# A change to a kernel

A Trainium2 kernel in Tile. Each change is traced through the code before it is run; then its result is given, and at the end why.

## The inputs

From the reference program:

~~~python
D_MODEL = 1024
BATCH = 1
SEQ = 512
DEPTH = 1
D_MIX = D_MODEL
HEAD_DIM = 64
SB_HEADS = 8
SB_WIDTH = SB_HEADS * HEAD_DIM
SG_HEADS = 8
SG_WIDTH = SG_HEADS * HEAD_DIM
D_IN = 3 * SB_WIDTH + 2 * SG_WIDTH
CHUNK = 128
Q_BLOCK = 128
N_GROUPS = 4
EXPERTS_PER_GROUP = 8
TOP_K = 2
D_EXPERT = 512
EPS = 1e-6
kernel_name = "hymba_style_stickbreak_sgmlp_hiermoe"
_drawn_inputs = setup_inputs
def setup_inputs(seed: int = 0) -> dict:
    key = jax.random.key(seed)
    ks = jax.random.split(key, 20)
    f32 = jnp.float32
    nrm = lambda k, shape, s: jax.random.normal(k, shape, f32) * s
    gain = lambda k, shape: 1.0 + 0.02 * jax.random.normal(k, shape, f32)
    L, G, E = DEPTH, N_GROUPS, EXPERTS_PER_GROUP
    return {
        "x": jax.random.normal(ks[0], (BATCH, SEQ, D_MODEL), f32),
        "attn_norm_g": gain(ks[1], (L, D_MODEL)),
        "w_in": nrm(ks[2], (L, D_MODEL, D_IN), D_MODEL ** -0.5),
        "sg_norm_g": gain(ks[3], (L, SG_WIDTH)),
        "w_spatial": nrm(ks[4], (L, SG_HEADS, CHUNK, CHUNK), CHUNK ** -0.5),
        "b_spatial": gain(ks[5], (L, SG_HEADS, CHUNK)),
        "sb_out_norm_g": gain(ks[6], (L, SB_WIDTH)),
        "sg_out_norm_g": gain(ks[7], (L, SG_WIDTH)),
        "w_out": nrm(ks[8], (L, D_MIX, D_MODEL), D_MIX ** -0.5),
        "ffn_norm_g": gain(ks[9], (L, D_MODEL)),
        "w_router_group": nrm(ks[10], (L, D_MODEL, G), D_MODEL ** -0.5),
        "b_router_group": nrm(ks[11], (L, G), 0.01),
        "w_router_expert": nrm(ks[12], (L, G, D_MODEL, E), D_MODEL ** -0.5),
        "b_router_expert": nrm(ks[13], (L, G, E), 0.01),
        "w_gate": nrm(ks[14], (L, G, E, D_MODEL, D_EXPERT), D_MODEL ** -0.5),
        "w_up": nrm(ks[15], (L, G, E, D_MODEL, D_EXPERT), D_MODEL ** -0.5),
        "w_down": nrm(ks[16], (L, G, E, D_EXPERT, D_MODEL), D_EXPERT ** -0.5),
        "final_norm_g": gain(ks[17], (D_MODEL,)),
    }
def setup_inputs(seed=0):
    import zlib
    import numpy as np
    out = dict(_drawn_inputs(seed))
    spreads = {}
    factors = {'sg_norm_g': 5.018,
     'b_spatial': 3.899,
     'sb_out_norm_g': 3.166,
     'sg_out_norm_g': 4.167,
     'ffn_norm_g': 3.012,
     'b_router_group': 4.4,
     'b_router_expert': 4.963,
     'final_norm_g': 2.876}
    for name, (base, spread) in spreads.items():
        noise = np.random.default_rng([zlib.crc32(name.encode()), seed]).standard_normal(out[name].shape)
        drawn = base * np.exp(spread * noise) if base else spread * noise
        out[name] = __import__('jax').numpy.asarray(drawn.astype(out[name].dtype))
    for name, factor in factors.items():
        out[name] = (out[name] * factor).astype(out[name].dtype)
    return out
~~~

## The kernel

This version passes the check below. Parts that the changes do not touch are left out, as marked.

~~~python
from contextlib import ExitStack
import concourse.bass as bass
import concourse.tile as tile
from concourse import mybir
from concourse.masks import make_identity
from concourse._compat import with_exitstack
F32 = mybir.dt.float32
F32R = mybir.dt.float32r
BF = mybir.dt.bfloat16
I32 = mybir.dt.int32
AF = mybir.ActivationFunctionType
OP = mybir.AluOpType
AX = mybir.AxisListType
ET = mybir.EngineType
PS = bass.MemoryType.PSUM
DR = bass.MemoryType.DRAM
P = 128
T = 512
NCH = 4
D = 1024
KD = 8
NH = 8
E = 32
F = 512
EPS = 1e-6
BIG = 1.0e30
SLOTS = 96
SL0 = 48
SL2 = 64
SL1 = SLOTS - SL0
R0 = SLOTS - SL2
PAD = 4096.0
NRB = 2
BUSY = (4, 2, 2, 6)
WARM = 10
LAG = 0
LEAD = 6
LEADT = 10
RPOOL = (1, 3)
PROG = ("qA aA qB f6 aB f2 tA hA lA tB sA f4 uA f2 x IA jA HB lB f1 mA eA f3 sB uB f3 x IB jB mB eB f5 x V f1",
        "qA aA qB aB f4 tA hA lA tB sA x f6 uA f4 IA jA HB lB mA eA f2 sB uB f2 IB jB mB eB f1 x V f2",
        "qA aA qB aB f4 tA hA lA tB sA x f6 uA f4 IA jA HB lB mA eA f2 sB uB f2 IB jB mB eB f1 x V f2",
        "w8 qA aA qB aB f4 tA hA lA tB sA x f6 uA f4 IA jA HB lB mA eA f2 sB uB f2 IB jB mB eB G f2 x V")
F1 = 7
NP = 2
E0 = 0
GUU = (0, 1)
NRC = 0
NSB = 8
NYB = 3
CB = 1
EV = (0, 1)
SPL = (0, 0, 1, 1, 2, 3, 4, 5, 5, 6, 7, 8, 9, 9, 9, 9, 9, 9)
POOLP = ((0, 2), (0, 2), (0,))
@with_exitstack
def layer_kernel(ctx, tc, xr, xT, gT, w_inT, w_inR, sgg, wsT, bsp, sbg, sog, w_out, ffp, ffg, wr, br,
                 w_gate, w_up, w_down, fing, out, dbg=None):
    nc = tc.nc
    dma = nc.sync.dma_start
    def bcast(ap2d, cols):
        return bass.AP(tensor=ap2d.tensor, offset=ap2d.offset, ap=[[0, P], [1, cols]])
    per = ctx.enter_context(tc.tile_pool(name="per", bufs=1))
    split = ctx.enter_context(tc.tile_pool(name="split", bufs=NSB))
    splits = [split] * NSB
    ringa = ctx.enter_context(tc.tile_pool(name="ringa", bufs=2))
    dram = ctx.enter_context(tc.tile_pool(name="dram", bufs=1, space=DR))
    h = per.tile([P, NCH, D], F32, name="h")
    xn_d = dram.tile([T, D], F32, name="xn_d")
    def raw_tile(name, pool=None):
        return (pool or ringa).tile([P, 4096], F32, tag="raw", name=name)
    def next_split():
        splits.append(splits.pop(0))
        return splits[-1]
    def more_splits(n, name, at):
        pool = ctx.enter_context(tc.tile_pool(name=name, bufs=n, side="right"))
        splits[at:at] = [pool] * n
    def split_piece(src, name, pool=False, at=None, later=None):
        if at is None:
            hi, lo = (next_split().tile(list(src.shape), F32R, tag="hi", name=f"{i}_{name}") for i in ("hi", "lo"))
        else:
            hi, lo = (at[0].tile(list(src.shape), F32R, tag=t_, bufs=at[1], name=f"{t_}_{name}")
                      for t_ in ("yh", "yl"))
        nc.scalar.copy(hi, src)
        def low(*i):
            (nc.gpsimd if pool else nc.vector).tensor_tensor(lo[:, *i], src[:, *i], hi[:, *i].bitcast(F32),
                                                             op=OP.subtract)
        if later is None:
            low()
        else:
            later.append(low)
        return hi, lo
    def mm3(ps, l, r, first, last):
        (lh, ll), (rh, rl) = l, r
        nc.tensor.matmul(ps, lh, rh, start=first, stop=False)
        nc.tensor.matmul(ps, lh, rl, start=False, stop=False)
        nc.tensor.matmul(ps, ll, rh, start=False, stop=last)
    fea_s, feb_s, xtp = ExitStack(), ExitStack(), ExitStack()
    fea = fea_s.enter_context(tc.tile_pool(name="fea", bufs=1))
    fec = fea_s.enter_context(tc.tile_pool(name="fec", bufs=1))
    feb = feb_s.enter_context(tc.tile_pool(name="feb", bufs=1))
    xt = xtp.enter_context(tc.tile_pool(name="xtp", bufs=1, side="right")).tile([P, KD, T], F32, name="xt")
    gTs = per.tile([P, KD], F32, name="gTs")
    wqk = [raw_tile("wqk0").rearrange("p (b k c) -> p b k c", b=4, k=KD), None, None]
    wrow = [None, None]
    def load_wT(t_, i):
        dma(wqk[t_][:, i], w_inT[:, t_ * 4 + i])
    begin = ExitStack()
    begin.enter_context(tc.manual_schedule())
    def load_wR(i):
        wrow[i] = raw_tile(f"wr{i}").rearrange("p (k c) -> p k c", k=KD)
        for k in range(0, KD, 2):
            dma(wrow[i][:, k:k + 2], w_inR[:, i, k:k + 2])
    dma(gTs, gT)
    for k in range(KD):
        if k % 2 == 0:
            for i in range(2):
                dma(wqk[0][:, i, k:k + 2], w_inT[:, i, k:k + 2])
        dma(xt[:, k], xT[:, k])
    load_wR(0)
    for c in range(NCH):
        dma(h[:, c], xr[c * P:(c + 1) * P])
    load_wT(0, 2)
    load_wT(0, 3)
    nc.scalar.preload_act_table_set("natural_log_exp_and_others")
    identf = per.tile([P, P], F32, name="identf")
    make_identity(nc, identf)
    jp = feb.tile([P, P], I32, name="jp")
    nc.gpsimd.iota(jp, pattern=[[1, P]], base=0, channel_multiplier=-1)
    mhalf = per.tile([P, NCH], F32, name="mhalf")
    nc.gpsimd.memset(mhalf, -0.5)
    slotf = per.tile([P, P], F32, name="slotf")
    nc.gpsimd.iota(slotf, pattern=[[1, P]], base=0, channel_multiplier=0, allow_small_or_imprecise_dtypes=True)
    second = per.tile([P, 1], F32, name="second")
    sec = feb.tile([P, P], F32, name="sec")
    nc.gpsimd.iota(sec, pattern=[[1, SL2], [0, 2]], base=R0, channel_multiplier=0,
                   allow_small_or_imprecise_dtypes=True)
    tlocf = per.tile([P, 1], F32, name="tlocf")
    nc.gpsimd.iota(tlocf, pattern=[[0, 1]], base=0, channel_multiplier=1, allow_small_or_imprecise_dtypes=True)
    codes = per.tile([P, NCH], F32, name="codes")
    nc.gpsimd.iota(codes, pattern=[[1, NCH]], base=-32, channel_multiplier=0, allow_small_or_imprecise_dtypes=True)
    tokc = per.tile([P, NCH], F32, name="tokc")
    nc.gpsimd.iota(tokc, pattern=[[P, NCH]], base=-int(PAD), channel_multiplier=1, allow_small_or_imprecise_dtypes=True)
    desc = per.tile([P, 32], F32, name="desc")
    nc.gpsimd.iota(desc, pattern=[[-1, 32]], base=32, channel_multiplier=0, allow_small_or_imprecise_dtypes=True)
    def rsqrt(dst, ms, n, add=EPS):
        nc.vector.tensor_scalar(ms, ms, add, None, op0=OP.add)
        nc.gpsimd.tensor_tensor(dst, ms, mhalf[:, :n], op=OP.pow)
    attp, zps = ExitStack(), ExitStack()
    mp = attp.enter_context(tc.tile_pool(name="mp", bufs=2, space=PS))
    zp = zps.enter_context(tc.tile_pool(name="zp", bufs=2, space=PS))
    def busy(pool, tag, n):
        ps = pool.tile([P, 512], F32, tag=tag, name="idle")
        for _ in range(n):
            nc.tensor.matmul(ps[:, :P], identf, identf, start=True, stop=True)
    xhi = fea.tile([P, KD, T], F32R, tag="mh", name="xhi")
    xlo = fea.tile([P, KD, T], F32R, tag="ml", name="xlo")
    def split_T(t_, i, pool=False):
        return split_piece(wqk[t_][:, i], f"w{t_}_{i}", pool)
    def split_pairs(i):
        hi, lo = (next_split().tile([P, KD, P], F32R, tag="hi", name=f"{n}_w0_{i}") for n in ("hi", "lo"))
        def pair(k):
            ks, src = slice(k, k + 2), wqk[0][:, i, k:k + 2]
            nc.scalar.copy(hi[:, ks], src)
            nc.vector.tensor_tensor(lo[:, ks], src, hi[:, ks].bitcast(F32), op=OP.subtract)
        return (hi, lo), pair
    (wq0, wq0_pair), (wk0, wk0_pair) = split_pairs(0), split_pairs(1)
    busy(mp, "mm", WARM)
    zq = zp.tile([P, 3, T], F32, tag="z", name="zq")
    for k in range(KD + LAG):
        if k < KD and k % 2 == 0:
            wq0_pair(k)
            wk0_pair(k)
        if k < KD:
            nc.scalar.activation(xhi[:, k], xt[:, k], AF.Copy, scale=gTs[:, k:k + 1])
            nc.vector.scalar_tensor_tensor(xlo[:, k], xt[:, k], gTs[:, k:k + 1], xhi[:, k].bitcast(F32),
                                           op0=OP.mult, op1=OP.subtract)
            mm3(zq[:, 0], (wq0[0][:, k], wq0[1][:, k]), (xhi[:, k], xlo[:, k]), k == 0, k == KD - 1)
        if k >= LAG:
            kk = k - LAG
            mm3(zq[:, 1], (wk0[0][:, kk], wk0[1][:, kk]), (xhi[:, kk], xlo[:, kk]), kk == 0, kk == KD - 1)
    nc.vector.scalar_tensor_tensor(sec, sec, 1.0, identf, op0=OP.mult, op1=OP.mult, accum_out=second)
    nc.vector.tensor_tensor(second, second, tlocf, op=OP.subtract)
    identb = feb.tile([P, P], BF, name="identb")
    nc.vector.tensor_copy(identb, identf)
    ucum = feb.tile([P, P], F32R, name="ucum")
    nc.vector.tensor_scalar(ucum, jp, 0.0, -1.0, op0=OP.is_le, op1=OP.mult)
    mones = feb.tile([P, P], F32R, name="mones")
    nc.vector.tensor_scalar(mones, jp, 0.0, -1.0, op0=OP.mult, op1=OP.add)
    cmask = feb.tile([P, P], BF, name="cmask")
    nc.vector.tensor_scalar(cmask, jp, 0.0, -BIG, op0=OP.is_le, op1=OP.mult)
    sggs = per.tile([P, NCH], F32, name="sggs")
    sbgs = per.tile([P, NCH], F32, name="sbgs")
    sogs = per.tile([P, NCH], F32, name="sogs")
    for t_, s_ in ((sggs, sgg), (sbgs, sbg), (sogs, sog)):
        dma(t_, s_)
    ms1 = per.tile([P, NCH], F32, name="ms1")
    rs1 = per.tile([P, NCH], F32, name="rs1")
    vgn = feb.tile([P, NCH, 512], F32, name="vgn")
    uT = feb.tile([P, NCH, T], F32, name="uT")
    sbT = feb.tile([P, NCH, T], F32, name="sbT")
    rsB = feb.tile([P, T], F32, name="rsB")
    xtp.close()
    att = ExitStack()
    ap_ = att.enter_context(tc.tile_pool(name="ap", bufs=1, side="right"))
    vr = ap_.tile([P, NCH, 512], F32, name="vr")
    steps, needs, at_step = [], [], [0]
    def add_T(t_, i, evac, lead, pool=False):
        cell, base = {}, len(steps)
        needs.append((base - lead, lambda: cell.update(w=split_T(t_, i, pool))))
        def step(k):
            if k == 0:
                cell["ps"] = mp.tile([P, T], F32, tag="mm", name=f"pT{t_}_{i}")
            w, wl = cell["w"]
            mm3(cell["ps"], (w[:, k], wl[:, k]), (xhi[:, k], xlo[:, k]), k == 0, k == KD - 1)
            if k == KD - 1:
                evac(cell["ps"])
        steps.extend((step, k) for k in range(KD))
    def add_R(i, evac, order, lead, pool):
        cell, base, seen = {}, len(steps), set()
        def split_R(j):
            cell[j] = split_piece(wrow[i][:, 2 * j:2 * j + 2], f"w{i}_{j}", j in pool)
        def step(c, k):
            if k == 0:
                cell["ps", c] = mp.tile([P, 512], F32, tag="mm", name=f"pR{i}_{c}")
            ps, ts_ = cell["ps", c], slice(c * P, (c + 1) * P)
            hi, lo = cell[k // 2]
            mm3(ps, (xhi[:, k, ts_], xlo[:, k, ts_]), (hi[:, k % 2], lo[:, k % 2]), k == 0, k == KD - 1)
            if k == KD - 1:
                evac(c, ps)
        for n, (c, k) in enumerate(order):
            if k // 2 not in seen:
                seen.add(k // 2)
                needs.append((base + n - lead, lambda j=k // 2: split_R(j)))
            steps.append((step, c, k))
    def ahead_of(n):
        while needs and needs[0][0] <= at_step[0] + n:
            needs.pop(0)[1]()
    def fill(n):
        for _ in range(n):
            ahead_of(0)
            f_, *a = steps[at_step[0]]
            at_step[0] += 1
            f_(*a)
    OFF = {0: 0, 1: 512, 3: 896, 2: 1024}
    ZW = 1280
    st, QK = {}, {}
    def evac_qk(hp, nm, ps, scale):
        t = ap_.tile([P, T], F32, tag="qk", bufs=2, name=f"{nm}{hp}")
        nc.vector.scalar_tensor_tensor(t, ps, scale, rsB, op0=OP.mult, op1=OP.mult)
        evacs.append(lambda: parts_qk(hp, nm, t))
    def parts_qk(hp, nm, t):
        st_ = ap_.tile([P, 2, T], F32R, tag=nm + "s", name=f"{nm}s{hp}")
        lo = ap_.tile([P, T], F32R, tag=nm + "l", name=f"{nm}l{hp}") if nm == "q" else None
        halves = slice(0, 64), slice(64, P)
        for r in range(2):
            own, other = halves[r], halves[1 - r]
            nc.scalar.copy(st_[own, r], t[own])
            if nm == "q":
                nc.scalar.copy(st_[other, r], t[own])
            nc.vector.tensor_tensor(st_[other, r] if lo is None else lo[own], t[own], st_[own, r].bitcast(F32),
                                    op=OP.subtract)
        QK[hp, nm] = (st_, lo)
    evacs = []
    def late_evacs():
        while evacs:
            evacs.pop(0)()
    def row_scales():
        for c in range(NCH):
            if c % 2 == 0:
                nc.scalar.activation(vgn[:, 2:4].rearrange("p a b -> p (a b)"), h[:, c], AF.Square,
                                     scale=1.0 / 32.0, accum_out=ms1[:, c:c + 1])
            else:
                nc.vector.scalar_tensor_tensor(vgn[:, 0:2].rearrange("p a b -> p (a b)"), h[:, c], 1.0 / 1024.0,
                                               h[:, c], op0=OP.mult, op1=OP.mult, accum_out=ms1[:, c:c + 1])
        rsqrt(rs1, ms1, NCH)
    def row_scales_T():
        for c in range(NCH):
            nc.tensor.transpose(zq[:, 2, c * P:(c + 1) * P], rs1[:, c:c + 1].to_broadcast([P, P]), identf)
        nc.scalar.copy(rsB, zq[:, 2])
    def att_qk(hd):
        hp, r0 = hd // 2, (hd % 2) * 64
        z = zp.tile([P, 1536], F32, tag="z", name=f"z{hd}")
        (qs, ql), (ks_, _) = QK[hp, "q"], QK[hp, "k"]
        rs_ = slice(r0, r0 + 64)
        for c in range(NCH):
            zc = z[:, OFF[c]:OFF[c] + T - c * P]
            ks = slice(c * P, (c + 1) * P)
            nc.tensor.matmul(zc, ks_[:, hd % 2, ks], qs[:, hd % 2, c * P:], start=c != 3, stop=False,
                             skip_group_check=True)
            nc.tensor.matmul(zc, ks_[rs_, hd % 2, ks], ql[rs_, c * P:], start=False, stop=False,
                             skip_group_check=True)
            nc.tensor.matmul(z[:, OFF[c]:OFF[c] + P], identb, cmask, start=False, stop=True, skip_group_check=True)
        st[hd] = {"z": z, "t": ap_.tile([P, ZW], F32, tag="t", bufs=2, name=f"t{hd}")}
    def att_act(hd):
        z, t = st[hd]["z"][:, :ZW], st[hd]["t"]
        nc.scalar.activation(t, z, AF.Abs)
        nc.scalar.activation(t, t, AF.Exp, scale=-1.0)
        nc.scalar.activation(t, t, AF.Ln, bias=1.0)
    def att_s(hd):
        z, t = st[hd]["z"][:, :ZW], st[hd]["t"]
        nc.vector.scalar_tensor_tensor(t, z, 0.0, t, op0=OP.max, op1=OP.add)
    def att_hi(hd, nm, copy):
        src = st[hd]["t"][:, 0 if nm == "s" else 512:]
        hi = st[hd][nm + "h"] = ap_.tile(list(src.shape), F32R, tag=nm + "h", name=f"{nm}h{hd}")
        copy(hi, src)
    def att_lo(hd, nm):
        src, hi = st[hd]["t"][:, 0 if nm == "s" else 512:], st[hd][nm + "h"]
        lo = st[hd][nm + "l"] = ap_.tile(list(src.shape), F32R, tag=nm + "l", name=f"{nm}l{hd}")
        nc.vector.tensor_tensor(lo, src, hi.bitcast(F32), op=OP.subtract)
    def att_sum(hd):
        t = st[hd]["t"]
        for a, b, n in ((OFF[2] + P, OFF[3], P), (OFF[1] + P, OFF[2], 2 * P)):
            nc.vector.tensor_tensor(t[:, a:a + n], t[:, a:a + n], t[:, b:b + n], op=OP.add)
    def att_cum(hd, lhs, nm, shift):
        z = st[hd]["z"]
        for x in (st[hd][nm + "h"], st[hd][nm + "l"]):
            for c in range(NCH - shift):
                w = T - (c + shift) * P
                src, dst = OFF[c + shift] - shift * 512, OFF[c] + shift * P
                nc.tensor.matmul(z[:, dst:dst + w], lhs, x[:, src:src + w], start=False, stop=False,
                                 skip_group_check=True)
    def att_exp(hd):
        nc.scalar.activation(st[hd]["t"], st[hd]["z"][:, :ZW], AF.Exp)
    def att_av(hp):
        for c in range(NCH):
            o, w = OFF[c], T - c * P
            for r in range(2):
                hd = 2 * hp + r
                nc.tensor.matmul(st[hd]["z"][r * 64:r * 64 + 64, c * P:512], vr[:, c, hd * 64:(hd + 1) * 64],
                                 st[hd]["t"][:, o:o + w], start=c == 0, stop=c == NCH - 1, skip_group_check=True)
        for r in range(2):
            nc.vector.tensor_copy(sbT[r * 64:r * 64 + 64, hp], st[2 * hp + r]["z"][r * 64:r * 64 + 64, :512])
    sqs, rsb = {}, {}
    def branch_sq(b, src, hp):
        if hp == 0:
            sqs[b] = feb.tile([P, T], F32, name=f"sq{b}")
            nc.scalar.activation(sqs[b], src[:, hp], AF.Square)
        else:
            t = feb.tile([P, T], F32, tag="sqt", bufs=2, name=f"sqt{b}_{hp}")
            nc.scalar.activation(t, src[:, hp], AF.Square)
            nc.gpsimd.tensor_tensor(sqs[b], sqs[b], t, op=OP.add)
    def branch_split(b, src, g, hp):
        nc.scalar.activation(mh[:, b * 4 + hp], src[:, hp], AF.Copy, scale=g[:, hp:hp + 1])
        nc.vector.scalar_tensor_tensor(ml[:, b * 4 + hp], src[:, hp], g[:, hp:hp + 1],
                                       mh[:, b * 4 + hp].bitcast(F32), op0=OP.mult, op1=OP.subtract)
    def branch_scale(b):
        pm = mp.tile([P, T], F32, tag="mm", name=f"pm{b}")
        for c in range(NCH):
            nc.tensor.matmul(pm[:, c:c + 1], sqs[b][:, c * P:(c + 1) * P], meanc, start=True, stop=True,
                             skip_group_check=True)
        msb = per.tile([P, NCH], F32, name=f"msb{b}")
        nc.vector.tensor_copy(msb, pm[:, :NCH])
        rsb[b] = per.tile([P, NCH], F32, name=f"rb{b}")
        rsqrt(rsb[b], msb, NCH)
    meanc = per.tile([P, 1], F32, name="meanc")
    nc.vector.memset(meanc, 1.0 / 512.0)
    wst = feb.tile([P, NH, P], F32, name="wst")
    bB = feb.tile([P, NCH, P], F32, name="bB")
    msv = per.tile([P, NCH], F32, name="msv")
    rsv = per.tile([P, NCH], F32, name="rsv")
    held = []
    def ev_vg(c, ps):
        if held is None:
            gelu_vg(c, ps)
        else:
            held.append(lambda: gelu_vg(c, ps))
    def gelu_vg(c, ps):
        nc.scalar.activation(vgn[:, c], ps, AF.Gelu_apprx_tanh, scale=rs1[:, c:c + 1])
        sq_ = feb.tile([P, T], F32, tag="sqt", bufs=2, name=f"sqv{c}")
        nc.scalar.activation(sq_, vgn[:, c], AF.Square, scale=512.0 ** -0.5, accum_out=msv[:, c:c + 1])
        rsqrt(rsv[:, c:c + 1], msv[:, c:c + 1], 1)
        nc.vector.tensor_scalar(vgn[:, c], vgn[:, c], rsv[:, c:c + 1], None, op0=OP.mult)
    def ev_u(hp, ps):
        nc.vector.tensor_tensor(uT[:, hp], ps, rsB, op=OP.mult)
        f_ = lambda: nc.scalar.activation(uT[:, hp], uT[:, hp], AF.Gelu_apprx_tanh)
        if held is None:
            f_()
        else:
            held.append(f_)
    def load_qk(t_):
        wqk[t_] = raw_tile(f"wqk{t_}").rearrange("p (b k c) -> p b k c", b=4, k=KD)
        for i in range(4):
            load_wT(t_, i)
    wo, PW = [None, None], {}
    def load_wo(b):
        wo[b] = raw_tile(f"wo{b}").rearrange("p (k c) -> p k c", k=NCH)
        for n in range(2):
            dma(wo[b][:, :, n * 512:(n + 1) * 512], w_out[b][:, :, n * 512:(n + 1) * 512])
    def split_wo(b, n, i):
        src = wo[b][:, 2 * i:2 * i + 2, n * 512:(n + 1) * 512]
        PW.setdefault((b, n), []).append(split_piece(src, f"o{b}_{n}_{i}"))
    def also(f_, *a):
        needs.append((needs[-1][0], lambda: f_(*a)))
    add_R(0, lambda c, ps: nc.scalar.activation(vr[:, c], ps, AF.Copy, scale=rs1[:, c:c + 1]),
          [(c, k) for j in range(4) for c in (0, 1) for k in (2 * j, 2 * j + 1)]
          + [(c, k) for c in (2, 3) for k in range(KD)], LEAD, RPOOL)
    also(load_wR, 1)
    for hp in range(1, NCH):
        for j, (nm, scale) in enumerate((("q", 0.125), ("k", 1.0))):
            add_T(hp // 2, 2 * (hp % 2) + j, lambda ps, hp=hp, nm=nm, scale=scale: evac_qk(hp, nm, ps, scale),
                  LEAD if (hp, j) == (1, 0) else LEADT, True)
        if hp % 2:
            also(load_qk, hp // 2 + 1)
    for hp in (0, 1):
        add_T(2, hp, lambda ps, hp=hp: ev_u(hp, ps), LEADT, True)
    add_R(1, ev_vg, [(c, k) for c in range(NCH) for k in range(KD)], LEAD, RPOOL)
    also(load_wo, 0)
    for hp in (2, 3):
        add_T(2, hp, lambda ps, hp=hp: ev_u(hp, ps), LEAD if hp == 2 else LEADT, True)
    also(load_wo, 1)
    fill(12)
    row_scales()
    fill(2)
    row_scales_T()
    evac_qk(0, "q", zq[:, 0], 0.125)
    evac_qk(0, "k", zq[:, 1], 1.0)
    fill(2)
    late_evacs()
    fill(F1)
    def both(hp):
        att_av(hp)
        branch_sq(0, sbT, hp)
    ops = {"q": att_qk, "a": att_act, "t": att_s, "s": att_sum, "e": att_exp,
           "h": lambda hd: att_hi(hd, "s", nc.vector.tensor_copy), "H": lambda hd: att_hi(hd, "s", nc.scalar.copy),
           "i": lambda hd: att_hi(hd, "n", nc.vector.tensor_copy), "I": lambda hd: att_hi(hd, "n", nc.scalar.copy),
           "l": lambda hd: att_lo(hd, "s"), "j": lambda hd: att_lo(hd, "n"),
           "u": lambda hd: att_cum(hd, ucum, "s", 0), "m": lambda hd: att_cum(hd, mones, "n", 1)}
    for hp in range(NCH):
        for x in PROG[hp].split():
            if x[0] == "f":
                fill(int(x[1:]))
            elif x == "x":
                late_evacs()
            elif x == "V":
                both(hp)
            elif x[0] == "w":
                ahead_of(int(x[1:]))
            elif x == "G":
                nc.scalar.preload_act_table_set("gelu_apprx_tanh_and_others")
                held, now = None, held
                for f_ in now:
                    f_()
            else:
                ops[x[0]](2 * hp + (x[1] == "B"))
    att.close()
    ringb = ctx.enter_context(tc.tile_pool(name="ringb", bufs=NRB, side="right"))
    more_splits(4, "split2", len(splits))
    keep = ctx.enter_context(tc.tile_pool(name="keep", bufs=1, side="right"))
    tril = feb.tile([P, P], F32, name="tril")
    nc.gpsimd.tensor_scalar(tril, jp, 0.0, None, op0=OP.is_ge)
    dma(wst, wsT)
    nc.gpsimd.tensor_tensor(wst, wst, tril[:, None, :].to_broadcast([P, NH, P]), op=OP.mult)
    for r in range(2):
        dma(bB[r * 64:(r + 1) * 64], bass.AP(tensor=bsp.tensor, offset=bsp.offset + r * P,
                                             ap=[[0, 64], [2 * P, NCH], [1, P]]))
    W = {}
    nraw = [0]
    def load_w(e, i):
        t_ = raw_tile(f"r{e}_{i}", rings[nraw[0] % len(rings)])
        nraw[0] += 1
        n = 4 if (e, i) == (E - 1, 2) else NP if e >= E0 else 1
        for j in range(n):
            js = slice(j * 4096 // n, (j + 1) * 4096 // n)
            dma(t_[:, js], (w_gate, w_up, w_down)[i][e][:, js])
        W.setdefault(e, [None] * 3)[i] = t_
    order = [(0, 0), (0, 1)] + [x for e in range(1, E - 1) for x in ((e, 0), (e - 1, 2), (e, 1))]
    order += [(E - 1, 0), (E - 1, 1), (E - 2, 2), (E - 1, 2)]
    nload = [0]
    def load_next(n=1):
        for x in order[nload[0]:nload[0] + n]:
            load_w(*x)
        nload[0] += n
    rings = [ringb] * NRB + [ringa] * 2
    load_next(NRB)
    wrs = fec.tile([P, KD, 36], F32, name="wrs")
    dma(wrs, wr)
    ffgs = fec.tile([P, KD], F32, name="ffgs")
    dma(ffgs, ffg)
    brB = fec.tile([P, 36], F32, name="brB")
    dma(brB, bcast(br, 36))
    fill(len(steps) - at_step[0] - 10)
    for n, i in ((0, 0), (0, 1), (1, 0)):
        split_wo(0, n, i)
    fill(10)
    nc.scalar.preload_act_table_set("natural_log_exp_and_others")
    mh = fea.tile([P, KD, T], F32R, tag="mh", name="mhi")
    ml = fea.tile([P, KD, T], F32R, tag="ml", name="mlo")
    zps.close()
    wp = ExitStack()
    op_ = wp.enter_context(tc.tile_pool(name="op", bufs=3, space=PS))
    tp = wp.enter_context(tc.tile_pool(name="tp", bufs=1, space=PS))
    rp = wp.enter_context(tc.tile_pool(name="rp", bufs=1, space=PS))
    def wo_mm(ps, b, n, c, *ks):
        ts_ = slice(c * P, (c + 1) * P)
        for k in ks:
            hi, lo = PW[b, n][k // 2]
            mm3(ps, (mh[:, b * 4 + k, ts_], ml[:, b * 4 + k, ts_]), (hi[:, k % 2], lo[:, k % 2]), k == 0, k == 3)
    def wo_add(ps, b, n, c):
        cs = slice(n * 512, (n + 1) * 512)
        nc.vector.scalar_tensor_tensor(h[:, c, cs], ps, rsb[b][:, c:c + 1], h[:, c, cs], op0=OP.mult, op1=OP.add)
    def mix(hp):
        mx = mp.tile([P, T], F32, tag="mm", name=f"mx{hp}")
        for c in range(NCH):
            for r in range(2):
                hd = 2 * hp + r
                nc.tensor.matmul(mx[r * 64:(r + 1) * 64, c * P:(c + 1) * P], vgn[:, c, hd * 64:(hd + 1) * 64],
                                 wst[:, hd], start=True, stop=True, skip_group_check=True)
        tmp = feb.tile([P, T], F32, tag="sqt", bufs=2, name=f"tm{hp}")
        nc.vector.scalar_tensor_tensor(tmp.rearrange("p (c t) -> p c t", c=NCH), mx.rearrange("p (c t) -> p c t", c=NCH),
                                       sggs[:, hp:hp + 1], bB[:, hp, None, :].to_broadcast([P, NCH, P]),
                                       op0=OP.mult, op1=OP.add)
        nc.vector.tensor_tensor(uT[:, hp], uT[:, hp], tmp, op=OP.mult)
    XS, PC, GU, HS, YS, SG, SEL = {}, {}, {}, {}, {}, {}, {}
    def split_w(e, i, *pcs, pool=None, at=None, later=None):
        for pc in pcs:
            src = W[e][i][:, pc * 1024:(pc + 1) * 1024].rearrange("p (a c) -> p a c", a=2)
            PC[e, i, pc] = split_piece(src, f"e{e}_{i}_{pc}", pc in (POOLP[i] if pool is None else pool), at, later)
    early_splits = [(split_wo, 0, 1, 1), (split_wo, 1, 0, 0), (split_wo, 1, 0, 1), (split_wo, 1, 1, 0),
                    (split_wo, 1, 1, 1)]
    early_splits += [(split_w, 0, 0, pc) for pc in range(4)]
    def ahead(u):
        for f_ in early_splits[SPL[u]:SPL[u + 1]]:
            f_[0](*f_[1:])
            if f_ in ((split_wo, 0, 1, 1), (split_w, 0, 0, 0), (split_w, 0, 0, 3)):
                load_next()
# ... lines 526 to 534 left out
    for u in range(8):
        n, c = divmod(u, 4)
        ps = op_.tile([P, 512], F32, tag="o", name=f"o0_{n}_{c}")
# ... lines 538 to 550 left out
    early = ctx.enter_context(tc.tile_pool(name="early", bufs=1, side="right"))
    xg = [early.tile([SLOTS, D], F32, name="xg0")]
    nc.gpsimd.memset(xg[0], 0.0)
    rws = ExitStack()
    rw = rws.enter_context(tc.tile_pool(name="rw", bufs=1))
    ffB = rw.tile([P, KD, P], F32, name="ffB")
    dma(ffB, bcast(ffp, D))
    trib = rw.tile([P, P], BF, name="trib")
    nc.gpsimd.tensor_scalar(trib, slotf, tlocf, None, op0=OP.is_gt)
    onesb = rw.tile([P, P], BF, name="onesb")
    nc.gpsimd.memset(onesb, 1.0)
    def labels(t_, *runs):
        o = 0
        for v, w, m in runs:
            nc.gpsimd.iota(t_[:, o:o + w * m], pattern=[[1, w], [0, m]], base=v, channel_multiplier=0,
                           allow_small_or_imprecise_dtypes=True)
            o += w * m
    lab1 = rw.tile([P, SL1], F32, name="lab1")
    labels(lab1, (SL2, R0, 1), (SL0, SL2 - SL0, 1))
    perm = early.tile([P, 2, P], F32, name="perm")
# ... lines 571 to 574 left out
    lg = rp.tile([P, NCH, 36], F32, name="lg")
    pos_ps = rp.tile([P, 160], F32, name="pos_ps")
    sps = mp.tile([P, 64], F32, tag="mm", name="sps")
    msh = rw.tile([P, 2, NCH], F32, name="msh")
    rs2 = per.tile([P, NCH], F32, name="rs2")
    L = rw.tile([P, NCH, 36], F32, name="L")
    G4 = L[:, :, :4]
    gm = rw.tile([P, NCH], F32, name="gm")
    m1 = rw.tile([P, NCH], F32, name="m1")
    m2 = rw.tile([P, NCH], F32, name="m2")
    oab = keep.tile([P, 2, NCH, 32], BF, name="oab")
    code = rw.tile([P, 2, NCH, 2, 32], BF, name="code")
    soh = rw.tile([P, 2, NCH, SL0], BF, name="soh")
    pos = keep.tile([P, 2, NCH], F32, name="pos")
    hT, xn = {}, {}
    def rt(name, *shape, dt=F32):
        return rw.tile([P, *shape], dt, name=name)
    def tred(o, i, op):
        nc.vector.tensor_reduce(o, i, axis=AX.X, op=op)
    def square(c, n):
        sq_ = rw.tile([P, 512], BF, tag="sq", bufs=1, name=f"rsq{c}_{n}")
        nc.scalar.activation(sq_, h[:, c, n * 512:(n + 1) * 512], AF.Square,
                             scale=1.0 / 32.0, accum_out=msh[:, n, c:c + 1])
        if n == 0:
            nc.vector.tensor_scalar(msh[:, 0, c:c + 1], msh[:, 0, c:c + 1], EPS, None, op0=OP.add)
        else:
            rsqrt(rs2[:, c:c + 1], msh[:, 1, c:c + 1], 1, msh[:, 0, c:c + 1])
    def with_gain(c, n, eng):
        if n == 0:
            xn[c] = rw.tile([P, KD, P], F32, tag="xn", bufs=2, name=f"xn{c}")
        ps_ = slice(n * 64, (n + 1) * 64)
        eng.tensor_tensor(xn[c][:, :, ps_], h[:, c, n * 512:(n + 1) * 512].rearrange("t (p k) -> t k p", k=KD),
                          ffB[:, :, ps_], op=OP.mult)
    def store_xn(c):
        nc.scalar.activation(xn[c], xn[c], AF.Copy, scale=rs2[:, c:c + 1])
        dma(xn_d[c * P:(c + 1) * P], xn[c])
    def turn(c, n):
        pt = tp.tile([P, 512], F32, tag="pt", name=f"pt{c}_{n}")
        for k in range(4):
            kk = n * 4 + k
            nc.tensor.transpose(pt[:, k * P:(k + 1) * P], h[:, c, kk * P:(kk + 1) * P], identf)
        hT[c, n] = rw.tile([P, 4, P], F32, tag="hT", bufs=2, name=f"hT{c}_{n}")
        nc.scalar.copy(hT[c, n], pt.rearrange("p (k t) -> p k t", k=4))
    def logits(c, n):
        for k in range(4):
            nc.tensor.matmul(lg[:, c], hT[c, n][:, k], wrs[:, n * 4 + k], start=n == 0 and k == 0,
                             stop=n == 1 and k == 3, skip_group_check=True)
    def first_max(name, val, mx, n):
        sc = rw.tile([P, n], F32, tag=f"sc{n}", bufs=2, name=name + "_s")
        m = rw.tile([P, 1], F32, tag="fm", bufs=4, name=name + "_m")
        nc.vector.scalar_tensor_tensor(sc, val, mx, desc[:, :n], op0=OP.is_equal, op1=OP.mult)
        yield
        tred(m, sc, OP.max)
        yield
        return sc, m
    def route(c):
# ... lines 631 to 636 left out
        pen = rw.tile([P, 4], F32, tag="pen", bufs=2, name=f"pen{c}")
        nc.vector.tensor_scalar(pen, sc, m, -BIG, op0=OP.not_equal, op1=OP.mult)
        yield
        em = rw.tile([P, 32], F32, tag="em", bufs=2, name=f"em{c}")
# ... lines 641 to 659 left out
    def go(n, *gens):
        for _ in range(n):
            for g in gens:
                next(g, None)
    def pos_mm(c):
        ms = [(trib if cc == c else onesb, oab[:, w, cc]) for cc in range(c + 1) for w in range(2)]
        for i, (l_, r_) in enumerate(ms):
            nc.tensor.matmul(pos_ps[:, c * 32:(c + 1) * 32], l_, r_, start=i == 0, stop=i == len(ms) - 1,
                             skip_group_check=True)
    def positions(c):
        for w in range(2):
            jk = rw.tile([P, 32], F32, tag="jk", bufs=2, name=f"jk{c}_{w}")
            nc.vector.scalar_tensor_tensor(jk, pos_ps[:, c * 32:(c + 1) * 32], 1.0, oab[:, w, c], op0=OP.mult,
                                           op1=OP.mult, accum_out=pos[:, w, c:c + 1])
        nc.vector.tensor_tensor(soh[:, :, c], slotf[:, None, :SL0].to_broadcast([P, 2, SL0]),
                                pos[:, :, c:c + 1].to_broadcast([P, 2, SL0]), op=OP.is_equal)
    def onehot(oh, lab, n, sh):
        nc.vector.tensor_tensor(oh[:, :, :n], lab[:, None, :n].to_broadcast([P, 8, n]),
                                sh.rearrange("p w c -> p (w c)")[:, :, None].to_broadcast([P, 8, n]), op=OP.is_equal)
    def shifted(base, pool, name):
        sh = pool.tile([P, 2, NCH], F32, tag="ssh", bufs=1, name=f"ssh{name}")
        nc.vector.tensor_scalar(sh, pos, float(-base), None, op0=OP.add)
        return sh
    def rows_mm(ps, oh, cs, n):
        for c in cs:
            for w in range(2):
                nc.tensor.matmul(ps[:n], oh[:, w, c], code[:, w, c].rearrange("p a e -> p (a e)"),
                                 start=w == 0 and c == 0, stop=w == 1 and c == NCH - 1, skip_group_check=True)
    def rows(ps, name, n):
        tl = rw.tile([P, 32], F32, tag="stl", bufs=1, name=f"stl{name}")
        nc.vector.tensor_scalar(tl[:n], ps[:n, :32], PAD, None, op0=OP.add)
        gi = keep.tile([P, 32], I32, name=f"gi{name}")
        nc.vector.scalar_tensor_tensor(gi[:n], ps[:n, 32:], 128.0, tl[:n], op0=OP.mult, op1=OP.add)
        return gi
    R = [route(c) for c in range(NCH)]
    for u in range(9):
        c, n = divmod(u, 2)
        pc, pn = divmod(u - 1, 2)
        if u < 8:
            ps = op_.tile([P, 512], F32, tag="o", name=f"o1_{n}_{c}")
# ... lines 700 to 737 left out
    ge = keep.tile([P, NCH, 4], F32, name="ge")
    rr = keep.tile([P, NCH], F32, name="rr")
# ... lines 740 to 748 left out
    for c in range(NCH):
        for w in range(2):
            nc.tensor.matmul(pos_ps[:, 128:160], onesb, oab[:, w, c], start=c == 0 and w == 0,
                             stop=c == NCH - 1 and w == 1, skip_group_check=True)
    GI = [rows(sps, "a", SL0)]
    def gather(e, part):
        n, o = ((SL0, SL1), (SL1, 0))[part]
        gi = GI[part]
        nc.gpsimd.indirect_dma_start(out=xg[e % 2][o:o + n], out_offset=None, in_=xn_d,
                                     in_offset=bass.IndirectOffsetOnAxis(ap=gi[:n, e:e + 1], axis=0),
                                     bounds_check=T - 1, oob_is_err=False)
    counts = {}
    def count(e, en):
        if (e, en) not in counts:
            counts[e, en] = nc.values_load(cnt[:1, e:e + 1], engines=[en], min_val=0, max_val=T)
        return counts[e, en]
    def over(e):
        with tc.If(count(e, ET.Pool) > SL0):
            gather(e, 1)
    gather(0, 0)
    cnt = keep.tile([P, 33], I32, name="cnt")
    nc.vector.tensor_copy(cnt[:, :32], pos_ps[:, 128:160])
    gb = tp.tile([P, 64], F32, tag="pt", name="spsb")
# ... lines 772 to 775 left out
    busy(op_, "o", BUSY[3])
    GI.append(rows(gb, "b", SL1))
    over(0)
    cmx = rt("cmx", 1)
    tred(cmx, pos_ps[:, 128:160], OP.max)
    two = keep.tile([P, 32], F32, name="two")
    nc.vector.tensor_scalar(two, pos_ps[:, 128:160], float(SL2), None, op0=OP.is_le)
    nc.vector.tensor_copy(cnt[:, 32:33], cmx)
    rsel = keep.tile([P, 32], F32, name="rsel")
# ... lines 785 to 789 left out
    late = ctx.enter_context(tc.tile_pool(name="late", bufs=1))
    xg.append(late.tile([SLOTS, D], F32, name="xg1"))
# ... lines 792 to 795 left out
    mo = ctx.enter_context(tc.tile_pool(name="mo", bufs=1))
    def tokens(name):
        t_ = mo.tile([P, T], mybir.dt.int16, tag="tokf", name="tokf" + name)
        nc.gpsimd.iota(t_, pattern=[[1, T]], base=0, channel_multiplier=0)
        return t_
    def weights(name):
        gs, den = (mo.tile([P, NCH], F32, tag=t_, name=t_ + name) for t_ in ("gs", "den"))
        cw = mo.tile([P, 2, NCH], F32, tag="cw", name="cw" + name)
        cf = mo.tile([P, 8, 2, 32], F32, tag="oh", bufs=2, name="cf" + name)
# ... lines 805 to 813 left out
    def slot_tables(ps, oh, cf):
        for i in range(8):
            nc.tensor.matmul(ps, oh[i], cf[:, i].rearrange("p a e -> p (a e)"), start=i == 0, stop=i == 7)
    psg = ctx.enter_context(tc.tile_pool(name="psg", bufs=2, space=PS))
    psm = ctx.enter_context(tc.tile_pool(name="psm", bufs=6, space=PS))
    def bank(name, *shape):
        return psm.tile([P, *shape], F32, tag="m", name=name)
    S2 = 2 * SLOTS
    def blocks(t_, k):
        return t_[:, :k * S2].rearrange("p (k s a) -> p k s a", k=k, a=2)
    def parts(xs, x):
        nc.scalar.copy(xs[:, :, :, 0], x)
        nc.vector.tensor_tensor(xs[:, :, :, 1], x, xs[:, :, :, 0].bitcast(F32), op=OP.subtract)
    xs2 = [mo.tile([P, KD * S2 + 2 * R0], F32R, name=f"xs_{i}") for i in range(2)]
    hs1 = mo.tile([P, 4 * S2 + 2 * R0], F32R, name="hs")
    for t_ in (*xs2, hs1):
        nc.scalar.activation(t_[:, -2 * R0:], identf[:, :2 * R0], AF.Copy, scale=0.0)
    def prep(e):
        xs = xs2[e % 2]
        for n in range(2):
            px = bank(f"px{e}_{n}", 4, SLOTS)
            for k in range(4):
                kk = 4 * n + k
                nc.tensor.transpose(px[:, k], xg[e % 2][:, kk * P:(kk + 1) * P], identf[:SLOTS, :SLOTS])
            ks = slice(4 * n, 4 * n + 4)
            parts(blocks(xs, KD)[:, ks], px)
        XS[e] = xs
        SEL[e] = mo.tile([P, SLOTS], F32, tag="sel", bufs=2, name=f"sel{e}")
        nc.vector.tensor_scalar(SEL[e], slotf[:, :SLOTS], rsel[:, e:e + 1], None, op0=OP.is_equal)
# ... lines 843 to 855 left out
    def gate_up(e, i):
        ps = GU[e, i] = psg.tile([P, F], F32, tag="gu", name=f"gu{e}_{i}")
        product(e, [(XS[e], k, PC[e, i, k // 2][0][:, k % 2], PC[e, i, k // 2][1][:, k % 2], ps)
                    for k in range(KD)], [k == 0 for k in range(KD)], [k == KD - 1 for k in range(KD)])
    def evac(e, i, eng=None, pool=None):
        SG[e, i] = (pool or mo).tile([P, 4, P], F32, tag="hi" if pool else "sg", name=f"sg{e}_{i}")
        (nc.scalar.copy, nc.vector.tensor_copy)[EV[i] if eng is None else eng](
            SG[e, i], GU[e, i].rearrange("s (p j) -> s j p", j=4))
    def turned(e, i):
        ft = bank(f"ft{e}_{i}", 4, SLOTS)
        for j in range(4):
            nc.tensor.matmul(ft[:, j], SG[e, i][:, j], SEL[e], start=True, stop=True, skip_group_check=True)
        return ft
    def act_gate(e):
        g = mo.tile([P, 4, SLOTS], F32, tag="g", name=f"g{e}")
        nc.scalar.activation(g, turned(e, 0), AF.Silu)
        SG[e] = g
    def gated(e):
        nc.vector.tensor_tensor(SG[e], turned(e, 1), SG[e], op=OP.mult)
    def act_up(e, hs=None):
        gated(e)
        HS[e] = hs1 if hs is None else hs
        parts(blocks(HS[e], 4), SG[e])
    def down(e):
        YS[e] = [bank(f"y{e}_{n}", 512) for n in range(2)]
        b = [(j, n) for j in range(4) for n in range(2)]
        product(e, [(HS[e], j, PC[e, 2, j][0][:, n], PC[e, 2, j][1][:, n], YS[e][n]) for j, n in b],
                [j == 0 for j, _ in b], [j == 3 for j, _ in b])
    def results(e, ph=None, pl=None, tag=None):
        if tag is None:
            yh = mo.tile([P, D], F32R, tag="yh", bufs=NYB, name=f"yh{e}")
            yl = mo.tile([P, D], F32R, tag="yl", bufs=NYB, name=f"yl{e}")
        else:
            yh, yl = ph.tile([P, D], F32R, tag=tag, name=f"yh{e}"), pl.tile([P, D], F32R, tag=tag, name=f"yl{e}")
        for n in range(2):
            cs = slice(n * 512, (n + 1) * 512)
            nc.scalar.activation(yh[:, cs], YS[e][n], AF.Copy, scale=tab[:, 1, e:e + 1])
            nc.vector.scalar_tensor_tensor(yl[:, cs], YS[e][n], tab[:, 1, e:e + 1], yh[:, cs].bitcast(F32),
                                           op0=OP.mult, op1=OP.subtract)
        YS[e] = (yh, yl)
    OHT = {}
    def target(e, at=None):
        OHT[e] = mo.tile([P, T], F32R, tag="oh", bufs=2, name=f"oh{e}") if at is None else at
        (nc.vector if at is None else nc.gpsimd).tensor_scalar(OHT[e], tokf, tab[:, 0, e:e + 1], None, op0=OP.is_equal)
    def add_rows(ps, e, u, first, last):
        (yh, yl), oh = YS[e], OHT[e]
        c, n = divmod(u, 2)
        for i, y in enumerate((yh, yl)):
            nc.tensor.matmul(ps, oh[:, c * P:(c + 1) * P], y[:, n * 512:(n + 1) * 512], start=first and i == 0,
                             stop=last and i == 1)
    def into_h(ps, u):
        c, n = divmod(u, 2)
        cs = slice(n * 512, (n + 1) * 512)
        nc.vector.tensor_tensor(h[:, c, cs], ps, h[:, c, cs], op=OP.add)
    def combine(es, *units):
        for u in units:
            ps = bank(f"cb{es[0]}_{u}", 512)
            for e in es:
                add_rows(ps, e, u, e == es[0], e == es[-1])
            into_h(ps, u)
    tab = keep.tile([P, 2, 32], F32, name="tab")
    def tables():
        tabd = mo.tile([P, 2, 32], F32, name="tabd")
        cf = weights("t")
        ohf = mo.tile([P, 8, SLOTS], F32, tag="yh", bufs=NYB, name="ohf")
# ... lines 921 to 936 left out
    EN = [ET.PE, ET.Activation, ET.DVE, ET.Pool, ET.SP]
    def big(e, nm, gi, tf, tok):
        def tl(name, *shape):
            return mo.tile([P, *shape], F32, tag="yh", bufs=NYB, name=name + nm)
        def weights_of(i):
            for j in range(4):
                w = mo.tile([P, 1024], F32, tag="yl", bufs=NYB, name=f"w2{nm}_{i}_{j}")
                dma(w, (w_gate, w_up, w_down)[i][e][:, j * 1024:(j + 1) * 1024])
                yield j, w
# ... lines 946 to 951 left out
        for n in range(2):
            px = bank(f"p2{nm}_{n}", 4, P)
            for k in range(4):
                kk = 4 * n + k
# ... lines 956 to 958 left out
        for i in range(2):
            ps = bank(f"g2{nm}_{i}", F)
            for j, w in weights_of(i):
                for a in range(2):
                    nc.tensor.matmul(ps, x2[:, 2 * j + a], w[:, a * 512:(a + 1) * 512], start=j == 0 and a == 0,
                                     stop=j == 3 and a == 1)
            pg.append(ps)
        g2 = tl("gg", 4, P)
        nc.scalar.activation(g2, pg[0].rearrange("s (p j) -> s j p", j=4), AF.Silu)
        nc.vector.tensor_tensor(g2, pg[1].rearrange("s (p j) -> s j p", j=4), g2, op=OP.mult)
        ft = bank(f"f2{nm}", 4, P)
        for j in range(4):
            nc.tensor.transpose(ft[:, j], g2[:, j], identf)
        h2 = tl("h2", 4, P)
        nc.vector.tensor_copy(h2, ft)
        y2 = tl("y2", D)
        py = [bank(f"yy{nm}_{n}", 512) for n in range(2)]
        for j, w in weights_of(2):
            for n in range(2):
# ... lines 978 to 982 left out
        for c in range(NCH):
            for n in range(2):
                cs = slice(n * 512, (n + 1) * 512)
                ps = bank(f"c2{nm}_{c}_{n}", 512)
                nc.tensor.matmul(ps, oh[:, c * P:(c + 1) * P], y2[:, cs], start=True, stop=True)
                nc.vector.tensor_tensor(h[:, c, cs], ps, h[:, c, cs], op=OP.add)
    def beyond():
        n_max = nc.values_load(cnt[:1, 32:33], engines=EN, min_val=0, max_val=T)
        with tc.If(n_max > SLOTS):
            tok, cf = tokens("b"), weights("b")
            for j in range(4):
                with tc.If(n_max > SLOTS + j * P):
                    oh2 = mo.tile([P, 8, P], F32, tag="yh", bufs=NYB, name=f"oh2{j}")
# ... lines 996 to 998 left out
                    tf = mo.tile([P, 2, 32], F32, tag="tf", name=f"tf{j}")
                    gi = mo.tile([P, 32], I32, tag="gi2", name=f"gi2{j}")
# ... lines 1001 to 1090 left out
    def adds(u, *es_):
        new = u not in last
        if new:
            last[u] = psg.tile([P, F], F32, tag="gu", name=f"cl{u}") if u in GUU else bank(f"cl{u}", 512)
        for e in es_:
            add_rows(last[u], e, u, new and e == es_[0], e == b)
    split_w(b, 0, 2, 3, pool=(2,))
    load_next()
# ... lines 1099 to 1120 left out
    finB = next_split().tile([P, D], F32, tag="hi", name="finB")
# ... lines 1122 to 1131 left out
    ms3 = per.tile([P, NCH, 2], F32, name="ms3")
    rs3 = per.tile([P, NCH], F32, name="rs3")
    sq3 = next_split().tile([P, 512], F32, tag="hi", name="sq3")
    o = [next_split().tile([P, D], F32, tag="hi", name=f"o{c}") for c in range(NCH)]
    def squares(c, n):
        cs = slice(n * 512, (n + 1) * 512)
        nc.scalar.activation(sq3, h[:, c, cs], AF.Square, scale=1.0 / 32.0, accum_out=ms3[:, c, n:n + 1])
    def mean(c):
        nc.vector.tensor_scalar(ms3[:, c, :1], ms3[:, c, :1], ms3[:, c, 1:], EPS, op0=OP.add, op1=OP.add)
        nc.gpsimd.tensor_tensor(rs3[:, c:c + 1], ms3[:, c, :1], mhalf[:, :1], op=OP.pow)
    def gained(c, *ns):
        cs = slice(ns[0] * 512, ns[-1] * 512 + 512)
        nc.gpsimd.tensor_tensor(o[c][:, cs], h[:, c, cs], finB[:, cs], op=OP.mult)
        return c, cs
    def scaled(c, cs, act=False):
        if act:
            nc.scalar.activation(o[c][:, cs], o[c][:, cs], AF.Copy, scale=rs3[:, c:c + 1])
        else:
            nc.vector.scalar_tensor_tensor(o[c][:, cs], h[:, c, cs], rs3[:, c:c + 1], finB[:, cs], op0=OP.mult,
                                           op1=OP.mult)
        dma(out[c * P:(c + 1) * P, cs], o[c][:, cs])
    halves = slice(0, 512), slice(512, D)
    def unit(u):
        c, n = divmod(u, 2)
        adds(u, *((a, b) if c > 0 else (b,)))
        into_h(last[u], u)
        squares(c, n)
# ... lines 1159 to 1187 left out
    def cols(v, n):
        return c(v.reshape(n, P).T)
# ... lines 1190 to 1213 left out
_OUT = (1, 512, 1024)
def kernel(**inputs):
# ... lines 1216 to 1220 left out
    aps = {k: nc.dram_tensor(k, a.shape, mybir.dt.from_np(a.dtype), kind="ExternalInput").ap()
           for k, a in arrays.items()}
    res = nc.dram_tensor("res", (T, D), F32, kind="ExternalOutput").ap()
# ... lines 1224 to 1228 left out
~~~

## The check

Each version is built for the chip and then run in the instruction-level simulator with its race detector on. The run must end, and the outputs must be finite and agree with the reference within bounds. A version can fail by a data race, a semaphore race, a deadlock, NaN or inf, wrong values, a read of memory that it has not written, or a refusal by the build. The simulator fills memory that was never written with NaN and refuses most reads of bytes that still belong to an earlier tile. Tile gives a tile its slot at its first write; tiles of one tag take their slots in the order in which the code first writes them, while other ready work may be reordered; a deadlock over slots is found when the kernel is built. The race detector takes semaphore waits and drains, with what follows from them, as order. Queue order serves between TensorE's matmuls and transposes, except in the row-tile case below; on another engine it does not order a compute instruction's write after an earlier compute instruction's read, whatever the distance. It also counts as data races, when nothing orders them, two engines on one PSUM bank and 32-partition quadrant, reads included; two matmuls from different row tiles of one tiling mode into one bank and quadrant; and two Pool instructions in which different Q7 cores both read or both write the same 16 partitions, the cores being counted from each operand's start partition. A wait on an engine's compute instruction covers its earlier compute instructions. Most reads of SBUF or PSUM bytes last written under another tensor's name are refused, padding included.

## Change 1, to the kernel above

~~~diff
--- before.py
+++ after.py
@@ -37,10 +37,10 @@
 LEAD = 6
 LEADT = 10
 RPOOL = (1, 3)
-PROG = ("qA aA qB f6 aB f2 tA hA lA tB sA f4 uA f2 x IA jA HB lB f1 mA eA f3 sB uB f3 x IB jB mB eB f5 x V f1",
-        "qA aA qB aB f4 tA hA lA tB sA x f6 uA f4 IA jA HB lB mA eA f2 sB uB f2 IB jB mB eB f1 x V f2",
-        "qA aA qB aB f4 tA hA lA tB sA x f6 uA f4 IA jA HB lB mA eA f2 sB uB f2 IB jB mB eB f1 x V f2",
-        "w8 qA aA qB aB f4 tA hA lA tB sA x f6 uA f4 IA jA HB lB mA eA f2 sB uB f2 IB jB mB eB G f2 x V")
+PROG = ("qA aA qB f6 aB f2 tA hA lA tB sA f4 uA f3 IA jA HB lB f1 mA eA x f3 sB uB f3 IB jB x f1 mB eB f5 x V f2",
+        "qA aA qB aB f4 tA hA lA tB sA x f6 uA f4 IA jA HB lB mA eA f2 sB uB f2 IB jB f1 mB x eB f1 V f2",
+        "qA aA qB aB f4 tA hA lA tB sA x f6 uA f4 IA jA HB lB mA eA f2 sB uB f2 IB jB f1 mB x eB f1 V f2",
+        "w8 qA aA qB aB f4 tA hA lA tB sA x f6 uA f4 IA jA HB lB mA eA f2 sB uB f2 IB jB f1 mB eB G f1 x V")
 F1 = 7
 NP = 2
 E0 = 0
~~~

### Trace

1. The diff has one hunk, the four `PROG` strings.
 - PROG[0]: `f2 x` after `uA` becomes `f3`; an `x` follows `eA`; the `x` before `IB` goes, and an `x f1` goes before `mB`; the final `f1` becomes `f2`.
 - PROG[1] and PROG[2]: `f1` moves from after `eB` to before `mB`, `x` moves to between `mB` and `eB`, and an `f1` stands before `V`.
 - PROG[3]: `f1` is added before `mB`, and `f2` after `G` becomes `f1`.
 - Touched, among others: the count `at_step`, the flushing of `evacs`, tags "qk", "qs", "ql", "ks" in `ap_`, and PSUM tag "mm" in `mp` (`bufs=2`). No shape or operand changes.

2. Step numbering from the `add_R`/`add_T` calls. `add_R(0)` takes 0–31. Pair 1 has q at 32–39 and k at 40–47; pair 2 has q at 48–55 and k at 56–63; pair 3 has q at 64–71 and k at 72–79. The u pieces 0 and 1 take 80–95, `add_R(1, ev_vg, ...)` takes 96–127, and the last u pieces take 128–143. Before PROG, `fill(12)`, `fill(2)`, `fill(2)` and `fill(F1)` run 23 steps.

3. PROG[0] by hand, steps done: f6 29, f2 31, f4 35, f3 38, f1 39, `x` (empty), f3 42 (q1 evacuated at 40), f3 45, `x` flushes q1, f1 46, f5 51 (k1 evacuated at 48), `x` flushes k1, `V`, f2 53. Are both parts of pair 1 ready for the next `qA`? Yes. Pair 0's `att_qk` calls, `qA` and `qB`, were issued earlier, so "qs" and "ks" can be released. `vr` is complete at 32. The earlier strings ended PROG[0] at 50.

4. PROG[1] from 53: `qA aA qB aB f4` gives 57, and q2 was evacuated at 56, so `x` flushes q2 into "qs". Its previous holder, `qs1`, was read by `att_qk(2)` and `att_qk(3)`, already issued. Then f6 63, f4 67 (k2 at 64), f2 69, f2 71, f1 72. Step 71 is the last of pair 3's q, so `evac_qk(3, "q", ...)` appends a second entry behind k2.

5. The next `x` runs `while evacs: evacs.pop(0)()`, hence `parts_qk(2,"k")` and then `parts_qk(3,"q")`. Is the slot for `qs3` free? `ap_` has `bufs=1`, and `st_ = ap_.tile([P, 2, T], F32R, tag=nm + "s", ...)` gives no other count. `qs2` is still to be read by `att_qk(4)` and `att_qk(5)`, issued only in PROG[2]. So `nc.scalar.copy(st_[own, r], t[own])` for pair 3 waits for them.

6. Could those readers go first? `att_qk(4)` needs a "z" slot of `zp` (`bufs=2`), which is held by heads 2 and 3 until `att_av(1)` has run. That needs `att_exp(3)`, the `eB` placed after this `x`. `tc.manual_schedule()` is entered at `begin`, and no printed line closes it, so ScalarE order follows the code. The skill pages state that the ScalarE queue is strict FIFO: the copy blocks `eB`, `eB` blocks `V`, `V` blocks `att_qk(4)`, and `att_qk(4)` blocks the copy. That is a cycle. The earlier strings had 69 steps done at this point's `x` and ended PROG[1] at 71, one short of that evacuation.

7. Remaining places, counting on: PROG[1] ends at 72 + 1 + 2 = 75. PROG[2]: f4 79, `x` (k3 not complete until 80), f6 85, f4 89, f2 91, f2 93, f1 94, `x` flushes k3, then f1 95 and f2 97. Pair 2's `ks` readers were issued at the start, so this place closes.

8. PROG[3] from 97: f4 101, f6 107, f4 111, f2 113, f2 115, f1 116, and only then `G`. During this `held` is a list, so `ev_vg` keeps its PSUM tiles until `G` runs `gelu_vg`. `pR1_0` ends at step 103 and `pR1_1` at 111, and both hold "mm" slots. Step 112 first writes `pR1_2`, a third tile for `bufs=2`.

9. Does something free a slot before `G`? The only readers of `pR1_0` are in `gelu_vg`, queued on ScalarE behind `eB`. `eB` needs `mB` on TensorE, which is issued behind the step 112 matmuls. That is a second cycle. The earlier strings stood at 110 at `G`, so step 112 came after the held gelus.

10. Operands, legality and SBUF size do not change. The left-out lines do not decide this; they follow or lie outside these fills. The forecast ranks the "qs" slot cycle in PROG[1] first, with the "mm" cycle in PROG[3] as an independent second. Both are waits for slots that the build should find, so a deadlock is expected.

Verdict before the run: it deadlocks (chance of passing: 3 in 100).

### Result

The version deadlocked.

~~~text
DeadlockException: Deadlock detected!
Tile wo0_1033 (needed by I-1034, InstDMACopy from kernel.py::388) is waiting for a slot of tag 'raw' of pool 'ringa' (bufs=2); all of that tag's slots are held by wqk2_716, wr1_309.
Tile qs3_808 (needed by I-810, InstTensorCopy from kernel.py::257) is waiting for a slot of tag 'qs' of pool 'ap' (bufs=1); all of that tag's slots are held by qs2_689.
If the tiles on a line above must be live at the same time, raise bufs= for their tag or give some of them another tag.
  line 1224, in kernel: with tile.TileContext(nc) as tc:
~~~

## Trying a fix

Step 5 names the message's second line: `qs3` waits for `qs2` in tag "qs" (`bufs=1`), at count 72. Its first line, `wo0` behind `wqk2` and `wr1`, is a later load caught behind. Step 9's "mm" cycle needs mending too: fewer steps per string, moved fills kept.

~~~diff
--- before.py
+++ after.py
@@ -38,7 +38,7 @@
 LEADT = 10
 RPOOL = (1, 3)
-PROG = ("qA aA qB f6 aB f2 tA hA lA tB sA f4 uA f3 IA jA HB lB f1 mA eA x f3 sB uB f3 IB jB x f1 mB eB f5 x V f2",
-        "qA aA qB aB f4 tA hA lA tB sA x f6 uA f4 IA jA HB lB mA eA f2 sB uB f2 IB jB f1 mB x eB f1 V f2",
-        "qA aA qB aB f4 tA hA lA tB sA x f6 uA f4 IA jA HB lB mA eA f2 sB uB f2 IB jB f1 mB x eB f1 V f2",
+PROG = ("qA aA qB f6 aB f2 tA hA lA tB sA f4 uA f3 IA jA HB lB f1 mA eA x f3 sB uB f3 IB jB x f1 mB eB f3 x V f1",
+        "qA aA qB aB f4 tA hA lA tB sA x f6 uA f4 IA jA HB lB mA eA f2 sB uB f2 IB jB f1 mB x eB f1 V f1",
+        "qA aA qB aB f4 tA hA lA tB sA x f6 uA f4 IA jA HB lB mA eA f2 sB uB f2 IB jB f1 mB x eB f1 V f1",
         "w8 qA aA qB aB f4 tA hA lA tB sA x f6 uA f4 IA jA HB lB mA eA f2 sB uB f2 IB jB f1 mB eB G f1 x V")
 F1 = 7
~~~

The strings now end at 50, 71, 92 and 112, as before the change. The `x` in PROG[1] comes at 69, past k2 at 64 and short of q3 at 72; k1 is complete at 48, before its `x` at 49. `G` comes at 111, before step 112 needs a third "mm" tile. The w8 look-ahead again starts at 92. The remaining risk is a wait brought in by the moved `x` or `f1` themselves, but their operands and slots come from work issued earlier. Chance of passing: 93 in 100.

The patched version passed the check.

The run confirms that the patched version builds and passes the check; it was not run on a chip. The patch cures the fault, since `qs3` is now first written in PROG[2], after the readers of `qs2`, `att_qk(4)` and `att_qk(5)`, have been issued. It gives up steps in three strings: `f5` becomes `f3`, and each final `f2` becomes `f1`. "fewer steps per string" is false for PROG[3], which stays as changed. No run tested the cuts separately, so the "mm" cure is not proven alone.

## Why change 1 failed

A flush may write a one-slot tile only after the current holder's readers have been issued, when those readers need work that stands behind the flush on the same engine. The rule comes from the message (`bufs=1`) and from the code's order.

Before the change only the step counts protected these lines. The `x` that ends PROG[1]'s flushes came at 69, and the string ended at 71, so `evac_qk(3, "q", ...)` ran in PROG[2], whose `x` follows `qA` and `qB`.

On a chip. The build stops while the instructions are being ordered, so no program exists and nothing reaches a chip.

The trace in hindsight. Steps 4 to 6 hold and decided the case. The message confirms the slot pair of step 5; it does not print the path through `eB`, which follows from the code. Step 6 rests on no printed line closing `manual_schedule`, with some lines left out.

The second fault, in steps 8 and 9, recounts correctly, but the message does not report it and no run tested it by itself. The patched version lacks it: PROG[3] starts from 92 and stands at 111 at `G`, so step 112 is issued after the held gelus.

To carry over. When fills or flushes are moved in such a hand-ordered schedule, recount the steps done at each flush and check that no flush writes a one-slot tile whose current holder's readers come later in that order and need work that stands behind the flush on one of its engines. Recount likewise how many PSUM tiles are held before the point that evacuates them.
